# Gated causal attention, pooling and memory attention with a projected residual output

A Trainium2 kernel in raw Bass, and a series of changes to it. Each change is traced through the code, then its result is given.

The kernel runs hand-placed instruction streams on the tensor, scalar, vector, GPSIMD and sync engines, with semaphores as the only order between them. A long loop over units `n` streams weight pieces through `w_raw`; the scalar engine copies each piece to a high part (`hi_done`), the vector engine subtracts to get a low part (`lo_done`), and the tensor engine multiplies and raises `piece_used`, four pieces behind the splitting. The groups U, GA0 and GM also carry attention jobs: scores, masking (not in GM), exponentials, transposes of the probabilities and weighing of the values, all through banks of `ps`. SBUF tensors that live at different times share bytes through the `early` stacks, which are closed so that the next tensor starts at the same place. The last groups project the gated branches, add the residual and normalise the rows.

## The inputs

The reference program's inputs, by name, type and shape:

~~~text
x: float32 [1, 256, 2048]
mem: float32 [1, 256, 2048]
norm_g: float32 [1, 2048]
mem_norm_g: float32 [1, 2048]
w_in: float32 [1, 2048, 6144]
w_mem_kv: float32 [1, 2048, 1024]
w_pool: float32 [1, 4, 128, 128]
pool_scale: float32 [1, 512]
w_out: float32 [1, 2048, 2048]
final_norm_g: float32 [2048]
~~~

## The kernel

This version passes the check below. Parts that the changes do not touch are left out, as marked.

~~~python
from contextlib import ExitStack
import concourse.bass as bass
from concourse import mybir
F32 = mybir.dt.float32
F32R = mybir.dt.float32r
ALU = mybir.AluOpType
ACT = mybir.ActivationFunctionType
AX = mybir.AxisListType
P = 128
D = 2048
S = 256
M = 256
HD = 128
KT = D // P
COLS = 512
NF = COLS // P
TH = S // P
EPS = 1e-6
SCALE = HD ** -0.5
WINDOWS = (2, 4, 8, 16)
PAD = WINDOWS[-1] // 2
MASKED = -3.0e35
TPP = 2
PPG = KT // TPP
MC = TPP * P
RAW = 8
HALVED = 3
HIGH_FIRST = 6
MEM_CHUNKS = (1, 2, 4, 6, 8, 10, 12)
SPLIT = 4
(MK, MV, Q0, Q1, K0, K1, V0, V1, U, GA0, GA1, GP, QM, GM, OUT0) = range(15)
GROUPS = OUT0 + D // COLS
LAST = GROUPS - 1
OUT1, OUT2 = OUT0 + 1, OUT0 + 2
(M2, M3, M6, N5, M4, M1, N7) = range(GROUPS, GROUPS + 7)
BLOCKS = 2
def pair_units(one, two):
    return ((N5, 0), (M2, 0), (N5, 1), (M2, 1), (one, 4), (M3, 0), (one, 5), (M1, 0), (M3, 1), (one, 6), (M1, 1),
            (M6, 0), (one, 7), (M4, 0), (M4, 1), (M6, 1), (two, 4), (N7, 0), (two, 5), (two, 6), (N7, 1), (two, 7))
def pair_loads(one, two):
    return ((M2, 0), (M2, 1), (one, 4), (M3, 0), (one, 5), (M3, 1), (M6, 0), (M6, 1), (one, 6), (one, 7),
            (two, 4), (two, 5), (two, 6), (two, 7))
PAIRS = ((K0, K1), (V0, V1), (OUT1, OUT2))
KP, VP, OP = range(len(PAIRS))
PAIR_UNITS = tuple(pair_units(*p) for p in PAIRS)
PAIR_LOADS = tuple(pair_loads(*p) for p in PAIRS)
LOADS = PAIR_LOADS[OP] + tuple((LAST, a) for a in range(PPG))
IN_PAIR = len(PAIR_UNITS[KP])
EXTRA = 2 * (IN_PAIR - 2 * PPG)
FEWER = 2 * (2 * PPG - len(PAIR_LOADS[KP]))
K_PAIR = K0 * PPG
V_PAIR = K_PAIR + IN_PAIR
V_END = V_PAIR + IN_PAIR
PAIR = OUT1 * PPG + EXTRA
LAST_UNIT = PAIR + IN_PAIR
UNITS = LAST_UNIT + PPG
BEGIN = (K_PAIR, V_PAIR, PAIR)
OUT_PIECE = OUT1 * PPG - FEWER
FIRST_PIECE = (K_PAIR, K_PAIR + len(PAIR_LOADS[KP]), OUT_PIECE)
F6, F7 = 1, 2
SUM_STEPS = {BEGIN[q] + step: (q, f, i) for q in range(len(PAIRS))
             for step, f, i in ((2, F6, 0), (4, F6, 1), (6, F7, 0), (9, F7, 1))}
SNAPS = {(M2, 1): 0, (N5, 1): 1, (M1, 1): 2, (M4, 1): 3}
SNAPS_ORDER = (1, 0, 2, 3)
X_SUM_STEPS = {Q0 * PPG + 2: 0, Q0 * PPG + 3: 1, Q0 * PPG + 4: 2, Q0 * PPG + 5: 3}
BANK = {K0: 0, K1: 2, V0: 4, V1: 6, OUT0: 0, OUT1: 4, OUT2: 6, LAST: 0}
TOKENS_ON_ROWS = (MV, K0, K1, V0, V1)
CAUSAL_JOBS = {U: 0, GA0: 1}
MEM_JOB = GM
JOBS = (U, GA0, GM)
FACTOR = {Q0: SCALE, Q1: SCALE, QM: SCALE, GA0: 0.5, GA1: 0.5, GP: 0.5, GM: 0.5}
BRANCHES = (U, GA0, GP, GM)
MEM_ROWS = V_PAIR + 16
SQUARE_STEPS = {16: (0,), 17: (1,), 18: (2,), 19: (3,),
                V_END + 2: (4,), V_END + 3: (5,), V_END + 4: (6,), V_END + 5: (7,)}
IN_COLUMN = {Q0: 0, Q1: 1, K0: 2, K1: 3, V0: 4, V1: 5, GA0: 6, GA1: 7, U: 8, GP: 9, QM: 10, GM: 11}
X_FIRST = PPG + 2
X_GAIN, POOL_SCALE = 0, KT
X_MEAN, MEM_MEAN = 20, V_END + 6
SPREAD_WRITE, SPREAD_READ = {V_PAIR + 8: 0, V_END + PPG: 1}, {V_PAIR + 18: 0, V_END + PPG + 5: 1}
K_TWO, K_TURNED, K_COPIED = V_PAIR + 6, V_PAIR + 9, V_PAIR + 11
GATES = (GA0, GA1, GP, GM)
LAST_PARTS = (slice(0, COLS // 2), slice(COLS // 2, COLS))
STORED = (slice(0, COLS), slice(COLS, D - COLS))
def build(nc, x, mem, x_t, mem_head, columns, w_in, w_mem_kv, w_pool, w_out, final_g, out):
    with ExitStack() as ctx:
        def sb(name, shape, dt=F32, stack=ctx):
            return stack.enter_context(nc.sbuf_tensor(name, shape, dt))
        def sem(name):
            return ctx.enter_context(nc.semaphore(name))
# ... lines 91 to 99 left out
        early.close()
        w_end = sb("w_end", [P, SPLIT, 2, TPP, COLS], F32R)
        early = ExitStack()
        mem_raw = sb("mem_raw", [P, KT + KT * S], F32, early)
        x_t_raw = sb("x_t_raw", [P, KT, S], F32, early)
        early.close()
        early = ExitStack()
        sb("y_of_branches", [P, (KT - NF) * 2 * S], F32, early)
        u_pad = sb("u_pad", [P, NF, PAD + S], F32, early)
        first_keys_lo = sb("first_keys_lo", [P, NF, S], F32R, early)
        early.close()
        early = ExitStack()
        mem_rows = sb("mem_rows", [P, TH, D], F32, early)
        v_hi = sb("v_hi", [P, 2 * COLS], F32R, early)
        v_lo = sb("v_lo", [P, 2 * COLS], F32R, early)
        early.close()
        early = ExitStack()
        x_f4 = sb("x_f4", [P, BLOCKS, TPP, COLS], F32, early)
        x_f567 = sb("x_f567", [P, BLOCKS, 3, TPP, COLS], F32, early)
        early.close()
        yT = sb("yT", [P, KT, 2, S], F32R)
        sb("past_yT", [P, 8 * KT])
        early = ExitStack()
        memT = sb("memT", [P, KT, 2, S], F32R, early)
# ... lines 124 to 154 left out
        mk_lo = sb("mk_lo", [P, NF, S], F32R, early)
        mv_lo = sb("mv_lo", [P, TH, COLS], F32R, early)
        early.close()
        fg = sb("fg", [P, D])
        early = ExitStack()
        rows = sb("rows", [P, TH, D], F32, early)
        early.close()
        early = ExitStack()
        probs = sb("probs", [P, NF, 2 * S], F32, early)
        first_keys_hi = sb("first_keys_hi", [P, NF, S], F32R, early)
        second_keys = sb("second_keys", [P, NF, P], F32, early)
        early.close()
        early = ExitStack()
        sum_a = sb("sum_a", [P, NF, PAD + S], F32, early)
        sum_b = sb("sum_b", [P, NF, PAD + S], F32, early)
        early.close()
        early = ExitStack()
        xs_hi = sb("xs_hi", [P, BLOCKS, 4, TPP, P], F32R, early)
        xs_lo = sb("xs_lo", [P, BLOCKS, 4, TPP, P], F32R, early)
        early.close()
        early = ExitStack()
        f4 = sb("f4", [P, BLOCKS, TPP, COLS], F32, early)
        early.close()
        early = ExitStack()
        end_scaled = sb("end_scaled", [P, TH, COLS], F32, early)
        early.close()
        probs_end = sb("probs_end", [P, NF, 2 * S])
        early = ExitStack()
        s_lo = sb("s_lo", [P, BLOCKS, 4, TPP, P], F32R, early)
        early.close()
        mem_probsT_hi = sb("mem_probsT_hi", [P, NF, 2 * S], F32R)
        early = ExitStack()
        snap = sb("snap", [P, len(SNAPS), COLS], F32, early)
        early.close()
        early = ExitStack()
        k_tok = sb("k_tok", [P, TH, 2 * COLS], F32, early)
        early.close()
        att = sb("att", [P, 2, NF, S])
        early = ExitStack()
        squares = sb("squares", [P, COLS], F32, early)
        early.close()
        part_b = sb("part_b", [P, NF, S])
        gate = sb("gate", [P, NF, S])
        ident = sb("ident", [P, P])
        mask = sb("mask", [P, P])
        ones = sb("ones", [P, P])
# ... lines 201 to 216 left out
        rstd_rows = nc.dram_tensor("rstd_rows", (2, TH, P), F32, kind="Internal").ap()
        ps = ctx.enter_context(nc.psum_tensor("ps", [P, 8, 512], F32))
# ... lines 219 to 261 left out
        mv_split = sem("mv_split")
        qm_hi_done = sem("qm_hi_done")
        qm_split = sem("qm_split")
        mem_probsT_split = sem("mem_probsT_split")
        pv_done = sem("pv_done")
        att_ready = sem("att_ready")
        u_ready = sem("u_ready")
        pads_zero = sem("pads_zero")
        pooled_ready = sem("pooled_ready")
        v_hi_done = sem("v_hi_done")
        second_turned = sem("second_turned")
        v_split = sem("v_split")
        first_keys_split = sem("first_keys_split")
        mixed = sem("mixed")
        gate_tanh = sem("gate_tanh")
        gate_att = sem("gate_att")
        y_ready = sem("y_ready")
        y_hi = sem("y_hi")
        y_lo = sem("y_lo")
        summed = sem("summed")
        sq_done = sem("sq_done")
        weighted = sem("weighted")
        half_used = sem("half_used")
# ... lines 285 to 308 left out
        def mem_columns(i):
            return slice(KT + MEM_CHUNKS[i] * S, KT + (*MEM_CHUNKS, KT)[i + 1] * S)
        def mem_t(kt):
            return mem_raw[:, KT + kt * S:KT + (kt + 1) * S]
        def bank0(g):
            return BANK.get(g, 4 * (g % 2))
        def in_pair(n):
            return K_PAIR <= n < V_END or PAIR <= n < LAST_UNIT
        def pair_of(n):
            return KP if n < V_PAIR else VP if n < PAIR else OP
        def unit(n):
            if in_pair(n):
                return PAIR_UNITS[pair_of(n)][n - BEGIN[pair_of(n)]]
            if n < PAIR:
                return divmod(n if n < K_PAIR else n - EXTRA, PPG)
            return LAST, n - LAST_UNIT
        def unit_in(q, g, a):
            return LAST_UNIT + a if g == LAST else BEGIN[q] + PAIR_UNITS[q].index((g, a))
        def piece_of(n):
# ... lines 328 to 333 left out
        def slot(p):
            return w_raw[:, p % RAW]
        def whole_of(n):
            if piece_of(n) is not None:
                return slot(piece_of(n))
            g, i = unit(n)
            sums4, sums567 = ((x_f4, x_f567), (v_f4, x_f567), (f4, f567))[pair_of(n)]
            return sums4[:, i] if g == N5 else sums567[:, i, {M4: 0, M1: F6, N7: F7}[g]]
        def sums_done(q, f, i):
            return list(SUM_STEPS.values()).index((q, f, i)) + 1
        def snaps_done(q, s):
            return len(SNAPS) * q + SNAPS_ORDER.index(s) + 1
        def halves_of(n):
            if LAST_UNIT <= n < LAST_UNIT + SPLIT:
                return w_end[:, n % SPLIT, 0], w_end[:, n % SPLIT, 1]
            return w_hi[:, n % SPLIT], w_lo[:, n % SPLIT]
        def pieces_to_split(n):
            ahead = n - (LAST_UNIT - SPLIT)
            if ahead < 0:
                return range(n + SPLIT, n + SPLIT + 1)
            return range(min(n + SPLIT + ahead, UNITS), min(n + SPLIT + ahead + 2, UNITS))
# ... lines 355 to 357 left out
            def mem_slices(i):
                sp.dma_start(mem_raw[:, mem_columns(i)], mem_head[:, mem_columns(i)]).then_inc(mem_landed[i], 16)
            def first_half(a):
                sp.dma_start(w_raw[:, a, 0], kv_dram[0, a, :, 0]).then_inc(first_landed[a], 16)
            def second_half(a):
                sp.dma_start(w_raw[:, a, 1], kv_dram[0, a, :, 1]).then_inc(landed[a], 16)
# ... lines 364 to 382 left out
            def slot_free(q, g, a):
                sp.wait_ge(lo_done, unit_in(q, g, a) + 1)
                if g == M6:
                    sp.wait_ge(f67_done, sums_done(q, F6, a))
                if g == M3:
                    sp.wait_ge(f67_done, sums_done(q, F7, a))
            def load(p, dram, col, a):
                sp.dma_start(slot(p), dram[col, a]).then_inc(landed[p % RAW], 16)
            def pair_load(q, p, dram, g, a):
                one, two = PAIRS[q]
                g, a = {M2: (two, 2 * a), M3: (two, 2 * a + 1), M6: (one, 2 * a + 1)}.get(g, (g, a))
                load(p, dram, g - OUT0 if q == OP else IN_COLUMN[g], a)
            def first_of_sums(q, f, dst, dram, column):
                for i in range(BLOCKS):
                    sp.dma_start(dst[:, i], dram[column, 2 * i]).then_inc((f4_landed, f5_landed)[f][q][i], 16)
# ... lines 398 to 474 left out
            def rstd_of(i):
                pool.wait_ge(ms_ready, i + 1)
                pool.tensor_tensor(rstd_in[:, i], ms_in[:, i], power[:, :], ALU.pow).then_inc(rstd_ready, 1)
            def add_f4(q, dst, dram, column):
                for k in range(BLOCKS):
                    pool.wait_ge(f4_landed[q][k], 16)
                    pool.dma_start(dst[:, k], dram[column, 2 * k], accum_op=ALU.add).then_inc(f4_summed[q][k], 16)
            def add_f5(q, dst, dram, column):
                for k in range(BLOCKS):
                    pool.wait_ge(f5_landed[q][k], 16)
                    pool.dma_start(dst[:, k, 0], dram[column, 2 * k + 1], accum_op=ALU.add).then_inc(f5_summed[q][k], 16)
# ... lines 486 to 530 left out
        def _(pe):
# ... lines 532 to 643 left out
            def turn_probs(g, pair):
                pe.wait_ge(probs_ready, 2 * JOBS.index(g) + pair + 1)
                for f in range(2 * pair, 2 * pair + 2):
                    b = bank0(g + 1) + f
# ... lines 648 to 652 left out
                    else:
                        for c in range(3):
                            m = pe.transpose(ps[:, b, c * P:(c + 1) * P], probs[:, f, c * P:(c + 1) * P], ident[:, :])
                m.then_inc(probs_turned, 1)
            def weigh_values(g, pair):
                pe.wait_ge(probsT_ready, 2 * JOBS.index(g) + pair + 1)
                if g == MEM_JOB:
                    pe.wait_ge(mv_split, 1)
                    pe.wait_ge(mem_probsT_split, pair + 1)
                else:
                    pe.wait_ge(v_split, 1)
                    pe.wait_ge(first_keys_split, 2 * JOBS.index(g) + pair + 1)
                    pe.wait_ge(second_turned, 2 * JOBS.index(g) + pair + 1)
                for f in range(2 * pair, 2 * pair + 2):
                    b = bank0(g + 1) + f
                    if g == MEM_JOB:
                        acc = ps[:, b, 0:S]
                        own = slice(f * HD, (f + 1) * HD)
                        for k in range(TH):
                            keys = slice(k * S, (k + 1) * S)
                            pe.matmul(acc, mv_hi[:, k, own], mem_probsT_hi[:, f, keys], start=(k == 0), stop=False)
                            pe.matmul(acc, mv_hi[:, k, own], mem_probsT_lo[:, f, keys], start=False, stop=False)
                            m = pe.matmul(acc, mv_lo[:, k, own], mem_probsT_hi[:, f, keys], start=False, stop=(k == 1))
                    else:
                        c = (NF * CAUSAL_JOBS[g] + f) * HD
                        pe.matmul(ps[:, b, 0:S], v_hi[:, c:c + HD], first_keys_hi[:, f, :], start=True, stop=False)
                        pe.matmul(ps[:, b, 0:S], v_hi[:, c:c + HD], first_keys_lo[:, f, :], start=False, stop=False)
                        pe.matmul(ps[:, b, 0:S], v_lo[:, c:c + HD], first_keys_hi[:, f, :], start=False, stop=False)
                        m = pe.matmul(ps[:, b, P:S], v[:, 1, c:c + HD], second_keys[:, f, :], start=False, stop=True)
                m.then_inc(pv_done, 1)
            def turn_keys():
                pe.wait_ge(evacuated, K1 + 1)
                for f in range(2 * NF):
                    for h in range(TH):
                        c = (f % 2) * S + h * P
                        m = pe.transpose(ps[:, bank0(K0) + f // 2, c:c + P], k_tok[:, h, f * HD:(f + 1) * HD], ident[:, :])
                m.then_inc(k_turned, 1)
            def keep_warm(count, bank):
                for i in range(count):
                    pe.matmul(ps[:, bank, 0:P], ones[:, :], ones[:, :], start=True, stop=True)
            def unit_of_pair(n):
# ... lines 694 to 703 left out
                if (g, a) == (PAIRS[q][1], 4):
                    pe.wait_ge(snapped, snaps_done(q, SNAPS[M4, 1]))
                pe.wait_ge(lo_done, n + 1)
                (pair_piece if g < GROUPS else block_product)(n).then_inc(piece_used, 1)
            pe.wait_ge(ones_ready, 1)
            keep_warm(11, 7)
            for n in range(PAIR):
                g, a = unit(n)
                if n == K_PAIR:
                    pe.wait_ge(evacuated, Q0 + 1)
                if n == V_PAIR:
                    pe.wait_ge(evacuated, Q1 + 1)
                if in_pair(n):
                    unit_of_pair(n)
# ... lines 718 to 720 left out
                if a == 0 and g >= 2:
                    pe.wait_ge(evacuated, g - 1)
                if a == 0 and g == U:
                    pe.wait_ge(kT_ready, 2)
                if a == 0 and g - 1 in BRANCHES:
                    pe.wait_ge(att_ready, 2 * (BRANCHES.index(g - 1) + 1))
                if n < HIGH_FIRST:
                    high_parts_first(n)
# ... lines 729 to 733 left out
                if g == OUT0 and a % 2 == 0:
                    pe.wait_ge(y_lo, a // 2 + 1)
                pe.wait_ge(lo_done, n + 1)
                if g == OUT0:
                    rows_are_tokens(n, yT).then_inc(piece_used, 1)
# ... lines 739 to 742 left out
                if g in JOBS:
                    if a == int(g == MEM_JOB):
                        pe.wait_ge(evacuated, g)
                        scores(g, 0)
                        scores(g, 1)
                    if a == 4 + int(g == GA0):
                        turn_probs(g, 0)
                        turn_probs(g, 1)
                    if a == 6:
                        weigh_values(g, 0)
                        weigh_values(g, 1)
                if g == GP and a == 5:
                    pe.wait_ge(wp_landed, 16)
                    pe.wait_ge(pooled_ready, NF)
                    for i in range(NF):
                        m = pe.matmul(ps[:, bank0(g + 1) + i, 0:S], wp[:, i, :], u_pad[:, i, PAD:], start=True, stop=True)
                    m.then_inc(mixed, 1)
            pe.wait_ge(evacuated, OUT0)
            for n in range(PAIR, LAST_UNIT):
                unit_of_pair(n)
            pe.wait_ge(summed, 1)
            for n in range(LAST_UNIT, UNITS):
                pe.wait_ge(lo_done, n + 1)
                m = rows_are_tokens(n, yT, range(0, 1))
            m.then_inc(half_used, 1)
# ... lines 768 to 772 left out
        def _(act):
            def split_hi(n):
                if SPLIT <= n < LAST_UNIT:
                    act.wait_ge(piece_used, n - SPLIT + 1)
                elif n == LAST_UNIT:
                    act.wait_ge(lo_done, LAST_UNIT)
                elif n >= LAST_UNIT + SPLIT:
                    act.wait_ge(piece_used, n - 2 * SPLIT + 1)
# ... lines 781 to 788 left out
                else:
                    act.wait_ge(f67_done, sums_done(pair_of(n), F6 if g == M1 else F7, i))
                act.activation(halves_of(n)[0], whole_of(n), ACT.Copy).then_inc(hi_done, 1)
            def split_first_hi(n, t):
                if t == 0:
                    act.wait_ge(first_landed[n], 16)
                    act.activation(w_hi[:, n, 0], w_raw[:, n, 0], ACT.Copy).then_inc(first_hi, 1)
                else:
                    act.wait_ge(landed[n], 16)
                    act.activation(w_hi[:, n, 1], w_raw[:, n, 1], ACT.Copy).then_inc(hi_done, 1)
            def square_rows(k):
                i, h, c = k // 4, k // 2 % 2, k % 2
                act.wait_ge(rows_landed[k // 2], 16)
                part = (rows, mem_rows)[i][:, h, c * D // 2:(c + 1) * D // 2]
                act.activation(part, part, ACT.Square, accum_out=ssq_in[:, i, h, c:c + 1]).then_inc(squared, 1)
            def mem_to_hi(kts):
                for kt in kts:
                    if kt == 0:
                        act.wait_ge(mem_first_landed, 16)
                    elif kt in MEM_CHUNKS:
                        act.wait_ge(mem_landed[MEM_CHUNKS.index(kt)], 16)
                    act.activation(memT[:, kt, 0], mem_t(kt), ACT.Copy,
                                   scale=mem_raw[:, kt:kt + 1]).then_inc(mem_hi, 1)
            def x_to_hi(b):
                act.wait_ge(x_landed[b], 16)
                for kt in (2 * b, 2 * b + 1):
                    m = act.activation(xT[:, kt, 0], x_t_raw[:, kt], ACT.Copy,
                                       scale=cols[:, X_GAIN + kt:X_GAIN + kt + 1])
                m.then_inc(x_hi, 1)
# ... lines 818 to 824 left out
                        c, w = (h * M, M) if g == MEM_JOB else (h * P, P + h * P)
                        dst = probs_end if g == MEM_JOB else probs
                        m = act.activation(dst[:, f, c:c + w], ps[:, bank0(g + 1) + f, c:c + w], ACT.Exp,
                                           scale=rstd_in[:, 0, h:h + 1],
                                           bias=nmax[:, f, h:h + 1], accum_out=sums[:, f, h:h + 1])
                m.then_inc(exp_done, 1)
            def copy_probsT(g, pair):
                j = 2 * JOBS.index(g) + pair
                act.wait_ge(probs_turned, j + 1)
                b = bank0(g + 1) + 2 * pair
                own = slice(2 * pair, 2 * pair + 2)
                if g == MEM_JOB:
                    act.activation(mem_probsT_hi[:, own, :], ps[:, b:b + 2, :], ACT.Copy).then_inc(probsT_ready, 1)
                    return
                if j >= 2:
                    act.wait_ge(pv_done, j - 1)
                act.activation(first_keys_hi[:, own, :], ps[:, b:b + 2, 0:S], ACT.Copy).then_inc(probsT_ready, 1)
                act.activation(second_keys[:, own, :], ps[:, b:b + 2, S:S + P], ACT.Copy).then_inc(second_turned, 1)
            def copy_att(g, pair):
                j = JOBS.index(g)
                act.wait_ge(pv_done, 2 * j + pair + 1)
                if g == MEM_JOB:
                    act.wait_ge(y_ready, 2)
                b = bank0(g + 1) + 2 * pair
                act.activation(att[:, min(j, 1), 2 * pair:2 * pair + 2], ps[:, b:b + 2, 0:S],
                               ACT.Copy).then_inc(att_ready, 1)
            def square_sum(h, c, i):
                if sq_count[0]:
                    act.wait_ge(sq_done, sq_count[0])
                act.activation(squares[:, 0:c.stop - c.start], x_res[:, h, c], ACT.Square, scale=D ** -0.5,
                               accum_out=ssq[:, h, i:i + 1]).then_inc(sq_done, 1)
                sq_count[0] += 1
            def squares_of(g):
                c = (g - OUT0) * COLS
                act.wait_ge(summed, g - OUT0 + 1)
                for h in range(TH):
                    square_sum(h, slice(c, c + COLS), g - OUT0)
# ... lines 862 to 882 left out
            for n in range(PAIR):
                g, a = unit(n)
                if in_pair(n):
# ... lines 886 to 899 left out
                    if n == MEM_ROWS:
                        act.wait_ge(lo_done, unit_in(VP, M4, 0) + 1)
                        act.wait_ge(f67_done, sums_done(VP, F7, 0))
                        for h in range(TH):
                            act.dma_start(mem_rows[:, h], mem_dram[h]).then_inc(rows_landed[TH + h], 16)
                    if n == K_COPIED:
                        act.wait_ge(k_turned, 1)
                        act.wait_ge(f67_done, sums_done(VP, F6, BLOCKS - 1))
                        for j in range(2):
                            act.activation(kT[:, NF * j:NF * (j + 1), :].rearrange("p (b f) s -> p b (f s)", b=2),
                                           ps[:, bank0(K0) + 2 * j:bank0(K0) + 2 * j + 2, :], ACT.Copy).then_inc(kT_ready, 1)
                    continue
                if a == PPG - 1 and g < OUT0 and g not in TOKENS_ON_ROWS:
                    act.wait_ge(piece_used, n + 1)
                    if g >= 1:
                        act.wait_ge(evacuated, g)
                    if g - 1 in GATES:
                        act.wait_ge(y_ready, GATES.index(g - 1) + 1)
                    act.activation(part_b[:, :, :], ps[:, bank0(g):bank0(g) + NF, S:2 * S], ACT.Copy,
                                   scale=FACTOR.get(g, 1.0)).then_inc(part_b_ready, 1)
# ... lines 920 to 923 left out
                if g == MEM_JOB and a == 0:
                    act.wait_ge(evacuated, QM + 1)
                    act.activation(qm_hi[:, :, :], qmT[:, :, :], ACT.Copy).then_inc(qm_hi_done, 1)
                for m in pieces_to_split(n):
                    split_hi(m)
# ... lines 929 to 932 left out
                        act.dma_start(rows[:, h], x_dram[h]).then_inc(rows_landed[h], 16)
                if n == X_FIRST:
                    act.wait_ge(cols_landed, 16)
                if X_FIRST <= n < X_FIRST + PPG:
                    x_to_hi(n - X_FIRST)
                spread(n)
                if g == GP and a == 1:
                    act.wait_ge(mk_scaled, 1)
                    act.activation(mk_hi[:, :, :], mkT[:, :, :], ACT.Copy).then_inc(mk_hi_done, 1)
                if g == U and a == 2:
                    act.wait_ge(evacuated, V1 + 1)
                    act.wait_ge(lo_done, unit_in(VP, N7, 1) + 1)
                    act.activation(v_hi[:, :], v[:, 0, :], ACT.Copy).then_inc(v_hi_done, 1)
                if g == GP and a == 3:
                    act.wait_ge(mv_scaled, 1)
                    act.activation(mv_hi[:, :, :], mv[:, :, :], ACT.Copy).then_inc(mv_hi_done, 1)
                if g in JOBS:
                    if a == int(g == MEM_JOB):
                        exps(g, 0)
                        exps(g, 1)
                    if a == 4 + int(g == GA0):
                        copy_probsT(g, 0)
# ... lines 955 to 958 left out
                if g == OUT0 and a == 0:
                    act.wait_ge(pv_done, 6)
                    for h in range(TH):
                        act.dma_start(x_res[:, h], x_dram[h]).then_inc(res_landed, 16)
# ... lines 963 to 970 left out
                if g in GATES and a == PPG - 1:
                    act.wait_ge(evacuated, g + 1)
                    act.activation(part_b[:, :, :], gate[:, :, :], ACT.Tanh).then_inc(gate_tanh, 1)
                if g - 1 in GATES:
                    i = GATES.index(g - 1)
                    if a == 1:
                        act.wait_ge(y_ready, i + 1)
                        act.activation(yT[:, NF * i:NF * (i + 1), 0], gate[:, :, :], ACT.Copy).then_inc(y_hi, 1)
                if n == Q0 * PPG + 6:
                    act.wait_ge(x_summed, 1)
                    act.activation(xs_hi[:, :, :, :, :], s_raw[:, :, :, :, :], ACT.Copy).then_inc(s_hi_done, 1)
                if g == OUT0 and a == 3:
                    act.wait_ge(s_summed, BLOCKS)
                    act.activation(s_hi[:, :, :, :, :], s_raw[:, :, :, :, :], ACT.Copy).then_inc(s_hi_done, 1)
            act.wait_ge(gate_att, len(GATES))
            for n in range(PAIR, UNITS):
                if unit(n) in SNAPS:
                    bank = bank0(OUT1) if unit(n)[0] == N5 else bank0(OUT2) + 1
                    act.wait_ge(piece_used, n + 1)
                    act.activation(snap[:, SNAPS[unit(n)]], ps[:, bank, :], ACT.Copy).then_inc(snapped, 1)
                for m in pieces_to_split(n):
                    split_hi(m)
# ... lines 993 to 1000 left out
            for h in range(TH):
# ... lines 1002 to 1009 left out
                act.wait_ge(rstd2_ready, h + 1)
                act.activation(end_scaled[:, h], end_scaled[:, h], ACT.Copy, scale=rstd[:, h:h + 1]).then_inc(finished_act, 1)
                act.wait_ge(finished_act, h + 1)
                act.dma_start(out_dram[h, :, end], end_scaled[:, h]).then_inc(stored, 16)
        @block.vector
        def _(dve):
            steps = [0]
            def settle(ins):
                steps[0] += 1
                ins.then_inc(dve_self, 1)
                dve.wait_ge(dve_self, steps[0])
            def split_lo(n):
                hi, lo = halves_of(n)
                dve.wait_ge(hi_done, n + 1)
                dve.tensor_tensor(lo, whole_of(n), hi.bitcast(F32), ALU.subtract).then_inc(lo_done, 1)
            def weight_sum(q, f, i):
                p = piece_of(unit_in(q, M6 if f == F6 else M3, i))
# ... lines 1027 to 1035 left out
                def part(s, k, h):
                    return xT[:, 0:BLOCKS * NF, k, h * P:(h + 1) * P].bitcast(F32).rearrange(
                        "p (i s t) c -> p i s t c", i=BLOCKS, s=2)[:, :, s]
# ... lines 1039 to 1053 left out
            def split_sums(lo, hi):
                dve.tensor_tensor(lo[:, :, :, :, :], s_raw[:, :, :, :, :], hi[:, :, :, :, :].bitcast(F32),
                                  ALU.subtract).then_inc(s_split, 1)
# ... lines 1057 to 1067 left out
            def second_of_pair(qp, dst, scales):
# ... lines 1069 to 1073 left out
                dve.tensor_scalar(dst[:, 1, second], ps[:, bank0(two) + 1, :], scales[1], None, ALU.mult
                                  ).then_inc(evacuated, 1)
            rstd_of_x = (rstd_in[:, 0, 0:1], rstd_in[:, 0, 1:2])
            of_keys = (KP, k_tok, rstd_of_x)
            of_values = (VP, v, rstd_of_x)
            def combine(h, g, s, op):
                c = (g - OUT0) * COLS
                dve.wait_ge(snapped, snaps_done(OP, s))
                dve.tensor_tensor(x_res[:, h, c:c + COLS], x_res[:, h, c:c + COLS], snap[:, s], op).then_inc(combined, 1)
            def add_products(g):
                c = (g - OUT0) * COLS
                dve.tensor_tensor(x_res[:, :, c:c + COLS], ps[:, bank0(g):bank0(g) + TH, :],
                                  x_res[:, :, c:c + COLS], ALU.add).then_inc(summed, 1)
            def mean_square(i):
                dve.wait_ge(squared, 4 * i + 4)
                settle(dve.tensor_reduce(ms_in[:, i], ssq_in[:, i], AX.X, ALU.add))
                dve.tensor_scalar(ms_in[:, i], ms_in[:, i], 1.0 / D, EPS, ALU.mult, ALU.add).then_inc(ms_ready, 1)
            def split_first_lo(n, t):
# ... lines 1092 to 1095 left out
                else:
                    dve.wait_ge(hi_done, n + 1)
                    dve.tensor_tensor(w_lo[:, n, 1], w_raw[:, n, 1], w_hi[:, n, 1].bitcast(F32), ALU.subtract
                                      ).then_inc(lo_done, 1)
            def mem_to_lo(kts):
                for kt in kts:
                    dve.wait_ge(mem_hi, kt + 1)
                    dve.scalar_tensor_tensor(out=memT[:, kt, 1], in0=mem_t(kt),
                                             scalar=mem_raw[:, kt:kt + 1],
                                             in1=memT[:, kt, 0].bitcast(F32),
                                             op0=ALU.mult, op1=ALU.subtract).then_inc(mem_lo, 1)
            def x_to_lo(b):
                dve.wait_ge(x_hi, b + 1)
# ... lines 1109 to 1113 left out
            def evacuate(g):
                if g == MV:
                    dve.tensor_copy(mv[:, :, :], ps[:, bank0(g):bank0(g) + TH, :]).then_inc(evacuated, 1)
                    return
                dst = {MK: mkT, QM: qmT, Q0: qT[:, 0:NF], Q1: qT[:, NF:],
                       U: u_pad[:, :, PAD:]}.get(g, gate)
                dve.wait_ge(part_b_ready, sum(i not in TOKENS_ON_ROWS for i in range(g + 1)))
                if g in GATES and g != GA0:
                    dve.wait_ge(y_lo, GATES.index(g))
                    dve.wait_ge(s_summed, min(GATES.index(g), BLOCKS))
                hi_part = ps[:, bank0(g):bank0(g) + NF, 0:S]
                m = dve.scalar_tensor_tensor(out=dst[:, :, :], in0=hi_part, scalar=FACTOR.get(g, 1.0),
                                             in1=part_b[:, :, :], op0=ALU.mult, op1=ALU.add)
                if g == U:
                    m.then_inc(evacuated, 1)
                    dve.wait_ge(evacuated, U + 1)
                    dve.wait_ge(rstd_spread[0], 16)
                    dve.tensor_tensor(dst[:, :, :], dst[:, :, :], x_rstd[:, :, :].to_broadcast([P, NF, S]), ALU.mult
                                      ).then_inc(u_ready, 1)
                    return
                if g not in (MK, Q0, Q1, QM):
                    dve.wait_ge(rstd_spread[0], 16)
                    settle(m)
                    m = dve.tensor_tensor(dst[:, :, :], dst[:, :, :], x_rstd[:, :, :].to_broadcast([P, NF, S]), ALU.mult)
                m.then_inc(evacuated, 1)
            def scale_max(own):
                dve.tensor_tensor(nmax[:, own, :], nmax[:, own, :], rstd_in[:, 0:1, :].to_broadcast([P, 2, TH]),
                                  ALU.mult).then_inc(max_ready, 1)
            def mask_and_max(g, pair):
                j = 2 * JOBS.index(g) + pair
                dve.wait_ge(scores_ready, j + 1)
                b = bank0(g + 1) + 2 * pair
                own = slice(2 * pair, 2 * pair + 2)
                if g == MEM_JOB:
                    settle(dve.tensor_reduce(nmax[:, own, :], ps[:, b:b + 2, :].rearrange("p f (h k) -> p f h k", h=TH),
                                             AX.X, ALU.max, negate=True))
                    scale_max(own)
                    return
                diag = ps[:, b:b + 2, :].rearrange("p f (h k) -> p f h k", h=TH)[:, :, :, 0:P]
                settle(dve.tensor_tensor(diag, diag, mask[:, :].rearrange("p (f h k) -> p f h k", f=1, h=1)
                                         .to_broadcast([P, 2, TH, P]), ALU.add))
                dve.tensor_reduce(nmax[:, own, 0:1], ps[:, b:b + 2, 0:P], AX.X, ALU.max, negate=True)
                settle(dve.tensor_reduce(nmax[:, own, 1:2], ps[:, b:b + 2, P:P + S], AX.X, ALU.max, negate=True))
                scale_max(own)
            def normalise(g, pair):
                j = 2 * JOBS.index(g) + pair
                dve.wait_ge(exp_done, j + 1)
                own = slice(2 * pair, 2 * pair + 2)
                settle(dve.reciprocal(rsum[:, own, :], sums[:, own, :]))
                for h in range(TH):
                    c, w = (h * M, M) if g == MEM_JOB else (h * P, P + h * P)
                    part = (probs_end if g == MEM_JOB else probs)[:, own, c:c + w]
                    m = dve.tensor_tensor(part, part, rsum[:, own, h:h + 1].to_broadcast([P, 2, w]), ALU.mult)
                m.then_inc(probs_ready, 1)
            def low(lo, whole, hi):
                return dve.tensor_tensor(lo[:, :, :], whole[:, :, :], hi[:, :, :].bitcast(F32), ALU.subtract)
            def turned_lo(pair):
                dve.wait_ge(probsT_ready, 2 * JOBS.index(MEM_JOB) + pair + 1)
                own = slice(2 * pair, 2 * pair + 2)
                b = bank0(MEM_JOB + 1) + 2 * pair
                dve.tensor_tensor(mem_probsT_lo[:, own], ps[:, b:b + 2, :], mem_probsT_hi[:, own].bitcast(F32),
                                  ALU.subtract).then_inc(mem_probsT_split, 1)
            def first_keys_low(g, pair):
                j = 2 * JOBS.index(g) + pair
                dve.wait_ge(probsT_ready, j + 1)
                dve.wait_ge(second_turned, j + 1)
                if j >= 2:
                    dve.wait_ge(pv_done, j - 1)
                own = slice(2 * pair, 2 * pair + 2)
                b = bank0(g + 1) + 2 * pair
                dve.tensor_tensor(first_keys_lo[:, own, :], ps[:, b:b + 2, 0:S], first_keys_hi[:, own, :].bitcast(F32),
                                  ALU.subtract).then_inc(first_keys_split, 1)
            def window_sums():
                dve.wait_ge(u_ready, 1)
                dve.wait_ge(pads_zero, 3)
                dve.wait_ge(consts_ready, 3 + NF)
                src = u_pad
                for i in range(NF):
                    dst, sh = (sum_a, sum_b)[i % 2], 1 << i
                    settle(dve.tensor_tensor(dst[:, i:, PAD:], src[:, i:, PAD:], src[:, i:, PAD - sh:PAD - sh + S],
                                             ALU.add))
                    src = dst
            def window_means(own):
                for i in own:
                    w = WINDOWS[i]
# ... lines 1199 to 1203 left out
                    dve.scalar_tensor_tensor(out=u_pad[:, i, rest], in0=total[:, i, rest], scalar=1.0 / w,
                                             in1=u_pad[:, i, rest], op0=ALU.mult, op1=ALU.subtract
                                             ).then_inc(pooled_ready, 1)
            dve.wait_ge(table_loaded, 1)
            dve.wait_ge(consts_ready, 3)
# ... lines 1209 to 1212 left out
            for n in range(PAIR):
# ... lines 1214 to 1240 left out
                if g == MEM_JOB and a == 0:
                    dve.wait_ge(qm_hi_done, 1)
                    low(qm_lo, qmT, qm_hi).then_inc(qm_split, 1)
                if g == MEM_JOB and a in (2, 3):
                    normalise(g, a - 2)
# ... lines 1246 to 1254 left out
                    mean_square(1)
                if g == GA0 and a == 4:
                    dve.wait_ge(rstd_ready, 2)
                    for h in range(TH):
                        m = dve.tensor_scalar(mv[:, h], mv[:, h], rstd_in[:, 1, h:h + 1], None, ALU.mult)
                    m.then_inc(mv_scaled, 1)
                if g == GP and a == 2:
                    dve.wait_ge(mk_hi_done, 1)
                    low(mk_lo, mkT, mk_hi).then_inc(mk_split, 1)
                if g == GP and a == 4:
                    dve.wait_ge(mv_hi_done, 1)
                    low(mv_lo, mv, mv_hi).then_inc(mv_split, 1)
                if g in JOBS:
                    if a == int(g == MEM_JOB):
                        mask_and_max(g, 0)
                        mask_and_max(g, 1)
                if g in CAUSAL_JOBS and a in (1, 2):
                    normalise(g, a - 1)
                if g == U and a == 3:
                    dve.wait_ge(v_hi_done, 1)
                    dve.tensor_tensor(v_lo[:, :], v[:, 0, :], v_hi[:, :].bitcast(F32), ALU.subtract).then_inc(v_split, 1)
                if g in CAUSAL_JOBS and a == 4 + int(g == GA0):
                    first_keys_low(g, 0)
                    first_keys_low(g, 1)
                if g == MEM_JOB and a == 4:
                    turned_lo(0)
                    turned_lo(1)
                if g == GA1 and a == 3:
                    window_means((0, 1))
                if g == GA1 and a == 4:
                    window_means((2, 3))
                if g - 1 in GATES:
                    i = GATES.index(g - 1)
# ... lines 1288 to 1291 left out
                    if a == 2:
                        dve.wait_ge(y_hi, i + 1)
                        own = slice(NF * i, NF * (i + 1))
                        dve.tensor_tensor(yT[:, own, 1], gate[:, :, :], yT[:, own, 0].bitcast(F32),
                                          ALU.subtract).then_inc(y_lo, 1)
                if n in X_SUM_STEPS:
                    x_sum(X_SUM_STEPS[n])
# ... lines 1299 to 1301 left out
                if g == OUT0 and a == 3:
                    dve.wait_ge(s_hi_done, 2)
                    dve.wait_ge(pv_done, 2 * len(JOBS))
                    split_sums(s_lo, s_hi)
                if n in SUM_STEPS:
# ... lines 1307 to 1311 left out
            for n in range(PAIR, UNITS):
# ... lines 1313 to 1322 left out
                if n == PAIR + 16:
                    dve.wait_ge(combined, 1)
                    combine(1, OUT1, 3, ALU.subtract)
                    dve.wait_ge(piece_used, unit_in(OP, M6, 1) + 1)
                    dve.wait_ge(combined, 4)
                    add_products(OUT1)
# ... lines 1329 to 1334 left out
            def add_last(h, bank, part):
                c = slice(end.start + part.start, end.start + part.stop)
                dve.tensor_tensor(x_res[:, h, c], ps[:, bank, part], x_res[:, h, c], ALU.add).then_inc(summed, 1)
            def weigh_last(h, part):
                c = slice(end.start + part.start, end.start + part.stop)
                return dve.tensor_tensor(end_scaled[:, h, part], x_res[:, h, c], fg[:, c], ALU.mult)
# ... lines 1341 to 1371 left out
def kernel(**inputs):
# ... lines 1373 to 1376 left out
    def turned(a):
        return a[0].T.reshape(KT, P, S).transpose(1, 0, 2)
    def pieces(w):
        return w[0].reshape(PPG, TPP, P, -1, COLS).transpose(3, 0, 2, 1, 4)
    def column(a):
        return a[0].reshape(-1, P).T
# ... lines 1383 to 1396 left out
    for name, a in laid_out.items():
        a = _np.ascontiguousarray(a)
        arrays[f"in_{name}"] = a
        args.append(nc.dram_tensor(f"in_{name}", a.shape, _mybir.dt.from_np(a.dtype), kind="ExternalInput").ap())
    args.append(nc.dram_tensor("out_0", (1, S, D), F32, kind="ExternalOutput").ap())
# ... lines 1402 to 1405 left out
~~~

## The check

Each version is built for the chip and then run in the instruction-level simulator with its race detector on. The run must end, and the outputs must be finite and agree with the reference within bounds. A version can fail by a data race (a PSUM bank conflict among them), a semaphore race, a deadlock, NaN or inf, wrong values, a read of memory that it has not written, or a refusal by the build. The simulator fills memory that was never written with NaN and refuses most reads of bytes that still belong to an earlier tile.

## Change 1, to the kernel above

~~~diff
--- before.py
+++ after.py
@@ -1176,7 +1176,6 @@
             def first_keys_low(g, pair):
                 j = 2 * JOBS.index(g) + pair
                 dve.wait_ge(probsT_ready, j + 1)
-                dve.wait_ge(second_turned, j + 1)
                 if j >= 2:
                     dve.wait_ge(pv_done, j - 1)
                 own = slice(2 * pair, 2 * pair + 2)
~~~

The change removes the vector engine's wait on second_turned in first_keys_low, so its subtraction follows probsT_ready and, for later jobs, pv_done. Two things are to be checked: whether the vector read of ps columns 0:S is allowed beside the scalar read of columns S:S + P in the same banks, and whether every later write to those banks still follows the copy into second_keys.

For a causal pair `copy_probsT` makes two scalar copies. The first reads `ps[:, b:b + 2, 0:S]` and raises probsT_ready; the second reads `ps[:, b:b + 2, S:S + P]` and raises second_turned. For U, bank0(g + 1) is 4 * (9 % 2) = 4, so pair 0 lies in banks 4 and 5. A bank holds 512 fp32 columns, so columns 0:256 and 256:384 share it.

With j = 0 the subtraction in `first_keys_low` now waits only for probsT_ready to be 1; the pv_done wait needs j >= 2. That count arises as the first copy ends, when the second copy goes on to read banks 4 and 5 on all 128 partitions. The vector engine reads columns 0:S of those banks meanwhile. The Trainium skill's page "PSUM — Partial Sum Buffer" makes a ScalarE read beside a VectorE read of one bank and quadrant a collision, disjoint columns included, with wrong data on the chip.

Later writes are covered: `weigh_values` itself still waits on second_turned before its matmuls. The two unordered reads remain a data race.

Verdict: it fails with a data race.

Result: the version failed with a data race.

~~~text
PsumBankConflict: PSUM bank conflict (core 0): DVE READ(ps) and the earlier Activation READ(ps) both use PSUM bank 4, partitions 0-31, and nothing orders them: the earlier instruction is Activation instruction #162 and engine DVE is only synchronized with Activation instructions through #161. Two engines may not access one 2048-byte PSUM bank within the same 32-partition quadrant at the same time, reads included and whether or not their bytes overlap (here partitions 0-127 on Activation and 0-127 on DVE): the bank is one single-ported RAM per partition and the hardware does not arbitrate. On trn2 the NEFF runs to completion and NRT reports TRAINIUM_NC_ERROR_TYPE_PSUM_COLLISION (NRT_EXEC_COMPLETED_WITH_ERR, code 1004), a colliding read can return corrupted data and a colliding Activation or DVE write is mostly dropped; measured for every pairing of a PE write, an Activation read or write and a DVE read or write in one block, clean across quadrants and across banks. Order the two with a semaphore wait, or put them on different banks. (neuron-cc's scheduler fences such pairs, in a pass concourse does not run; Tile serializes the accesses to each PSUM bank.)
[cut]
~~~

## Change 2, to the kernel above

~~~diff
--- before.py
+++ after.py
@@ -169,6 +169,12 @@
         sum_b = sb("sum_b", [P, NF, PAD + S], F32, early)
         early.close()
         early = ExitStack()
+        pooled_hi = sb("pooled_hi", [P, NF, S], F32R, early)
+        pooled_lo = sb("pooled_lo", [P, NF, S], F32R, early)
+        wp_hi = sb("wp_hi", [P, NF, P], F32R, early)
+        wp_lo = sb("wp_lo", [P, NF, P], F32R, early)
+        early.close()
+        early = ExitStack()
         xs_hi = sb("xs_hi", [P, BLOCKS, 4, TPP, P], F32R, early)
         xs_lo = sb("xs_lo", [P, BLOCKS, 4, TPP, P], F32R, early)
         early.close()
@@ -268,6 +274,8 @@
         u_ready = sem("u_ready")
         pads_zero = sem("pads_zero")
         pooled_ready = sem("pooled_ready")
+        pool_hi_done = sem("pool_hi_done")
+        pool_split = sem("pool_split")
         v_hi_done = sem("v_hi_done")
         second_turned = sem("second_turned")
         v_split = sem("v_split")
@@ -752,10 +760,12 @@
                         weigh_values(g, 0)
                         weigh_values(g, 1)
                 if g == GP and a == 5:
-                    pe.wait_ge(wp_landed, 16)
-                    pe.wait_ge(pooled_ready, NF)
+                    pe.wait_ge(pool_split, 2)
                     for i in range(NF):
-                        m = pe.matmul(ps[:, bank0(g + 1) + i, 0:S], wp[:, i, :], u_pad[:, i, PAD:], start=True, stop=True)
+                        acc = ps[:, bank0(g + 1) + i, 0:S]
+                        pe.matmul(acc, wp_hi[:, i, :], pooled_hi[:, i, :], start=True, stop=False)
+                        pe.matmul(acc, wp_hi[:, i, :], pooled_lo[:, i, :], start=False, stop=False)
+                        m = pe.matmul(acc, wp_lo[:, i, :], pooled_hi[:, i, :], start=False, stop=True)
                     m.then_inc(mixed, 1)
             pe.wait_ge(evacuated, OUT0)
             for n in range(PAIR, LAST_UNIT):
@@ -939,6 +949,11 @@
                 if g == GP and a == 1:
                     act.wait_ge(mk_scaled, 1)
                     act.activation(mk_hi[:, :, :], mkT[:, :, :], ACT.Copy).then_inc(mk_hi_done, 1)
+                if g == GP and a == 2:
+                    act.wait_ge(wp_landed, 16)
+                    act.wait_ge(pooled_ready, NF)
+                    act.activation(wp_hi[:, :, :], wp[:, :, :], ACT.Copy).then_inc(pool_hi_done, 1)
+                    act.activation(pooled_hi[:, :, :], u_pad[:, :, PAD:], ACT.Copy).then_inc(pool_hi_done, 1)
                 if g == U and a == 2:
                     act.wait_ge(evacuated, V1 + 1)
                     act.wait_ge(lo_done, unit_in(VP, N7, 1) + 1)
@@ -1261,6 +1276,10 @@
                 if g == GP and a == 2:
                     dve.wait_ge(mk_hi_done, 1)
                     low(mk_lo, mkT, mk_hi).then_inc(mk_split, 1)
+                if g == GP and a == 3:
+                    dve.wait_ge(pool_hi_done, 2)
+                    low(wp_lo, wp, wp_hi).then_inc(pool_split, 1)
+                    low(pooled_lo, u_pad[:, :, PAD:], pooled_hi).then_inc(pool_split, 1)
                 if g == GP and a == 4:
                     dve.wait_ge(mv_hi_done, 1)
                     low(mv_lo, mv, mv_hi).then_inc(mv_split, 1)
~~~

The change splits wp and the pooled values into high and low parts and replaces each pooling matmul by three over those parts. Two things are to be checked: whether the bytes under pooled_hi, pooled_lo, wp_hi and wp_lo hold no other live data from their writing to their last read, and whether pool_hi_done and pool_split order every write before its reader without blocking an engine.

The new stack starts where probs starts: pooled_hi and pooled_lo (4096 bytes each) cover probs, sum_a and most of sum_b; wp_hi and wp_lo (2048 each) cover first_keys_hi and the end of sum_b. The scalar copies stand at n = 102, behind `split_hi(106)`, which waits for piece_used 103. Matmuls complete in program order, so GA0's `turn_probs` and `weigh_values` (units 89 and 90) are past. pooled_ready is NF = 4 only after `window_means` has read the sums. The next user, probs_end, is written at n = 117, behind `split_hi(121)` and piece_used 118, after the matmuls of unit 105. In between the bytes hold nothing else.

Two scalar copies bring pool_hi_done to the 2 that the vector engine awaits at n = 103; its two subtractions bring pool_split to the 2 that the tensor engine awaits at n = 105. wp_landed and pooled_ready are covered through the scalar copies. Each wait looks back: pooled_ready comes from vector iterations 95 and 96, and `split_hi(107)` needs no tensor unit after 103. No engine is blocked.

Verdict: it passes the check.

Result: the version passed the check.

## Change 3, to the kernel above

~~~diff
--- before.py
+++ after.py
@@ -659,10 +659,6 @@
                 if g == MEM_JOB:
                     pe.wait_ge(mv_split, 1)
                     pe.wait_ge(mem_probsT_split, pair + 1)
-                else:
-                    pe.wait_ge(v_split, 1)
-                    pe.wait_ge(first_keys_split, 2 * JOBS.index(g) + pair + 1)
-                    pe.wait_ge(second_turned, 2 * JOBS.index(g) + pair + 1)
                 for f in range(2 * pair, 2 * pair + 2):
                     b = bank0(g + 1) + f
                     if g == MEM_JOB:
~~~

The change removes the tensor engine's waits on v_split, first_keys_split and second_turned before the causal matmuls in weigh_values. Two things are to be checked: whether v_hi, v_lo, first_keys_lo and second_keys are fully written before these matmuls read them, and whether the vector and scalar reads of the turned probabilities in ps finish before the matmuls write the same banks.

At U the scalar engine copies v_hi at a == 2 and first_keys_hi at a == 4, the latter under probsT_ready, which `weigh_values` still awaits. v_lo comes from the vector engine at a == 3, first_keys_lo at a == 4, and second_keys from the scalar copy behind the one that raises probsT_ready. The lo_done wait of unit 82 asks for 83; piece 82 belongs to iteration 78, a == 2, ahead of v_lo and first_keys_lo. So the second, third and fourth matmul of a head read unguarded buffers.

The first matmul, ahead of those, reads only v_hi and first_keys_hi, but it writes `ps[:, b, 0:S]` with b = 4 * (9 % 2) = 4. `first_keys_low(g, 0)` reads `ps[:, b:b + 2, 0:S]`, banks 4 and 5, after waiting for second_turned as well. The tensor engine may go once probsT_ready is 1, before that subtraction has read the bank. Write and read meet in one bank on all quadrants, over the same columns, with nothing between them: a data race, and on the chip a collision over probabilities not yet subtracted.

Verdict: it fails with a data race.

Result: the version failed with a data race.

~~~text
PsumBankConflict: PSUM bank conflict (core 0): PE WRITE(ps) and the earlier DVE READ(ps) both use PSUM bank 4, partitions 0-31, and nothing orders them: the earlier instruction is DVE instruction #171 and engine PE is only synchronized with DVE instructions through #167. Two engines may not access one 2048-byte PSUM bank within the same 32-partition quadrant at the same time, reads included and whether or not their bytes overlap (here partitions 0-127 on DVE and 0-127 on PE): the bank is one single-ported RAM per partition and the hardware does not arbitrate. On trn2 the NEFF runs to completion and NRT reports TRAINIUM_NC_ERROR_TYPE_PSUM_COLLISION (NRT_EXEC_COMPLETED_WITH_ERR, code 1004), a colliding read can return corrupted data and a colliding Activation or DVE write is mostly dropped; measured for every pairing of a PE write, an Activation read or write and a DVE read or write in one block, clean across quadrants and across banks. Order the two with a semaphore wait, or put them on different banks. (neuron-cc's scheduler fences such pairs, in a pass concourse does not run; Tile serializes the accesses to each PSUM bank.)
[cut]
~~~
